# A change to a kernel

A Trainium2 kernel in Tile. Each change is traced through the code before it is run; then its result is given, and at the end why.

## The inputs

From the reference program:

~~~python
D_MODEL = 1024
BATCH = 1
SEQ = 2048
DEPTH = 1
HG_HEADS = 8
HG_DK = 128
HG_DV = D_MODEL // HG_HEADS
HG_CHUNK = 64
RET_HEADS = 8
RET_DV = D_MODEL // RET_HEADS
RET_DK = RET_DV // 2
RET_CHUNK = 128
ROPE_BASE = 10000.0
EPS = 1e-6
HG_Q = HG_HEADS * HG_DK
HG_V = HG_HEADS * HG_DV
RET_Q = RET_HEADS * RET_DK
RET_V = RET_HEADS * RET_DV
SPLITS = [HG_Q, HG_Q, HG_V, HG_V, RET_Q, RET_Q, RET_V, RET_V, D_MODEL, D_MODEL]
D_IN = sum(SPLITS)
kernel_name = "hybrid_hgrn2_retention_gated_block"
_drawn_inputs = setup_inputs
def setup_inputs(seed: int = 0) -> dict:
    key = jax.random.key(seed)
    ks = jax.random.split(key, 12)
    f32 = jnp.float32
    x = jax.random.normal(ks[0], (BATCH, SEQ, D_MODEL), f32)
    c = jax.random.normal(ks[1], (BATCH, D_MODEL), f32)
    norm_g = 1.0 + 0.05 * jax.random.normal(ks[2], (DEPTH, D_MODEL), f32)
    w_ada = 0.5 * D_MODEL ** -0.5 * jax.random.normal(ks[3], (DEPTH, D_MODEL, 3 * D_MODEL), f32)
    b_ada = 0.02 * jax.random.normal(ks[4], (DEPTH, 3 * D_MODEL), f32)
    w_in = D_MODEL ** -0.5 * jax.random.normal(ks[5], (DEPTH, D_MODEL, D_IN), f32)
    hg_lb_logits = 0.5 * jax.random.normal(ks[6], (DEPTH + 1, HG_Q), f32)
    hg_norm_g = 1.0 + 0.05 * jax.random.normal(ks[7], (DEPTH, HG_V), f32)
    ret_norm_g = 1.0 + 0.05 * jax.random.normal(ks[8], (DEPTH, RET_V), f32)
    w_out = D_MODEL ** -0.5 * jax.random.normal(ks[9], (DEPTH, D_MODEL, D_MODEL), f32)
    final_g = 1.0 + 0.05 * jax.random.normal(ks[10], (D_MODEL,), f32)
    return {"x": x, "c": c, "norm_g": norm_g, "w_ada": w_ada, "b_ada": b_ada,
            "w_in": w_in, "hg_lb_logits": hg_lb_logits, "hg_norm_g": hg_norm_g,
            "ret_norm_g": ret_norm_g, "w_out": w_out, "final_g": final_g}
def setup_inputs(seed=0):
    import zlib
    import numpy as np
    out = dict(_drawn_inputs(seed))
    spreads = {}
    factors = {'norm_g': 4.096, 'b_ada': 3.833, 'hg_lb_logits': 8.0, 'hg_norm_g': 8.0, 'ret_norm_g': 8.0}
    for name, (base, spread) in spreads.items():
        noise = np.random.default_rng([zlib.crc32(name.encode()), seed]).standard_normal(out[name].shape)
        drawn = base * np.exp(spread * noise) if base else spread * noise
        out[name] = __import__('jax').numpy.asarray(drawn.astype(out[name].dtype))
    for name, factor in factors.items():
        out[name] = (out[name] * factor).astype(out[name].dtype)
    return out
~~~

## The kernel

This version passes the check below. Parts that the changes do not touch are left out, as marked.

~~~python
from contextlib import ExitStack, contextmanager
from itertools import chain
import concourse.bass as bass
import concourse.tile as tile
from concourse import mybir
from concourse.masks import make_identity
from concourse._compat import with_exitstack
F32 = mybir.dt.float32
F32R = mybir.dt.float32r
I32 = mybir.dt.int32
U8 = mybir.dt.uint8
AF = mybir.ActivationFunctionType
ALU = mybir.AluOpType
AX = mybir.AxisListType
PSUM = bass.MemoryType.PSUM
DRAM = bass.MemoryType.DRAM
EPS = 1e-6
D = 1024
L = 2048
P = 128
KT = D // P
H = 8
NP = H // 2
SB = 1024
NSB = L // SB
BLK = 512
NBLK = SB // BLK
CH = SB // P
NQP = 4
NV = 8
NRAW = 2
RING = 9
NGA = 6
GAP = 9.0
NPD = 3
LAG = 4
@with_exitstack
def tile_hybrid(ctx: ExitStack, tc: tile.TileContext, a: dict, out: bass.AP):
    nc = tc.nc
    V, S, G = nc.vector, nc.scalar, nc.gpsimd
    class InOrder:
        def __init__(self):
            self.on = False
        def matmul(self, **kw):
            made = nc.tensor.matmul(**kw)
            return tc.keep_in_program_order(made) if self.on else made
        def transpose(self, **kw):
            made = nc.tensor.transpose(**kw)
            return tc.keep_in_program_order(made) if self.on else made
    PE = InOrder()
    cpool = ctx.enter_context(tc.tile_pool(name="cpool", bufs=1))
    hpool = ctx.enter_context(tc.tile_pool(name="hpool", bufs=1))
    wpool = ctx.enter_context(tc.tile_pool(name="wpool", bufs=1))
    upool = ctx.enter_context(tc.tile_pool(name="upool", bufs=1))
    dpool = ctx.enter_context(tc.tile_pool(name="dpool", bufs=1, space=DRAM))
    pp = ctx.enter_context(tc.tile_pool(name="pp", bufs=1, space=PSUM))
    def dense_ps(name):
        return pp.tile([P, 512], F32, name=name, tag="pd", bufs=NPD)
    small = {"o": 2, "lv": 1}
    def small_ps(name, tag):
        return pp.tile([P, 512], F32, name=name, tag=tag, bufs=small[tag])
    def const(name, shape, src, dt=F32):
        t = cpool.tile(shape, dt, name=name, tag=name)
        nc.sync.dma_start(out=t, in_=src)
        return t
    lates = []
    def const_(name, shape, src, dt=F32):
        t = cpool.tile(shape, dt, name=name, tag=name)
        lates.append((t, src))
        return t
    def late_consts():
        m32 = upool.tile([P, 512], I32, name="m32", tag="sg", bufs=3)
        nc.sync.dma_start(out=m32[:, 0:66], in_=a["msk"])
        G.tensor_copy(
            out=msk, in_=m32[:, 0:64].rearrange("p (l t) -> p l t", l=4).unsqueeze(2).broadcast_to([P, 4, 16, 16])
        )
        G.tensor_copy(out=dmsk, in_=m32[:, 64:66].unsqueeze(1).broadcast_to([P, 16, 2]))
        for t, src in lates:
            nc.sync.dma_start(out=t, in_=src)
    ident = cpool.tile([P, P], F32, name="ident", tag="ident")
    make_identity(nc, ident)
    mhalf = cpool.tile([P, 1], F32, name="mhalf", tag="mhalf")
    V.memset(mhalf, -0.5)
    ones = cpool.tile([P, P], F32, name="ones", tag="ones")
# ... lines 85 to 87 left out
    def rstd_of(dst, ss, width, n, eps=None):
        if eps is None:
            G.tensor_scalar(out=ss, in0=ss, scalar1=1.0 / n, scalar2=EPS, op0=ALU.mult, op1=ALU.add)
        else:
            V.scalar_tensor_tensor(out=ss, in0=ss, scalar=1.0 / n, in1=eps, op0=ALU.mult, op1=ALU.add)
        G.tensor_tensor(out=dst, in0=ss, in1=mhalf.broadcast_to([P, width]), op=ALU.pow)
    lbt = cpool.tile([P, 4 * H], F32, name="lbt", tag="lbt")
    lb = cpool.tile([P, H], F32, name="lb", tag="lb")
    omlb = cpool.tile([P, H], F32, name="omlb", tag="omlb")
# ... lines 97 to 104 left out
    sc = cpool.tile([P, KT], F32, name="sc", tag="sc")
# ... lines 106 to 112 left out
    def ada_load(kt):
        for i in range(2):
            if kt % 2 or not kt:
                was[kt, i] = hpool.tile([P, D], F32, name=f"wa{kt}_{i}", tag="h1", bufs=8)
            elif i == 0:
                both = upool.tile([P, 2049], F32, name=f"wa{kt}", tag="k", bufs=1)
                was[kt, 0], was[kt, 1] = both[:, 0:D], both[:, D : 2 * D]
            nc.sync.dma_start(out=was[kt, i], in_=a["w_ada"][kt, i])
    def ada_row_of_c():
        scb = hpool.tile([P, D], F32, name="scb", tag="h1", bufs=8)
        dgs = upool.tile([P, 2049], F32, name="dgs", tag="k", bufs=1)
        for i in range(2):
            dg = dgs[:, i * 512 : (i + 1) * 512]
            for k4 in range(4):
                kt = 4 * i + k4
                V.tensor_scalar(
                    out=dg[:, k4 * P : (k4 + 1) * P], in0=ident, scalar1=sc[:, kt : kt + 1], scalar2=None, op0=ALU.mult
                )
            ps = dense_ps(f"scp{i}")
            PE.matmul(out=ps, lhsT=ones, rhs=dg, start=True, stop=True)
            V.tensor_copy(out=scb[:, i * 512 : (i + 1) * 512], in_=ps)
        return scb
    def ada(kt, scb):
        m = cpool.tile([P, 2], F32, name=f"modp{kt}", tag=f"modp{kt}")
        for i in range(2):
            w = was[kt, i]
            V.tensor_tensor_reduce(
                out=w, in0=w, in1=scb, scale=1.0, scalar=bad[:, i * KT + kt : i * KT + kt + 1], op0=ALU.mult, op1=ALU.add,
                accum_out=m[:, i : i + 1],
            )
        V.tensor_tensor(out=m[:, 1:2], in0=m[:, 1:2], in1=ng[:, kt : kt + 1], op=ALU.mult)
        modp[kt], amul[kt] = m[:, 0:1], m[:, 1:2]
    def ada_row(j):
        acc = upool.tile([P, 512], F32, name=f"acc{j}", tag="qk", bufs=2)
        bg_ = upool.tile([P, 512], F32, name=f"gate{j}", tag="tr", bufs=3)
        nc.sync.dma_start(out=bg_, in_=a["bgate"][:, j * 512 : (j + 1) * 512].broadcast_to([P, 512]))
        for k2 in range(KT // 2):
            w = wpool.tile([P, 2, 512], F32, name=f"wg{j}_{k2}", tag="raw", bufs=NRAW)
            nc.sync.dma_start(out=w, in_=a["w_gate"][j, 2 * k2 : 2 * k2 + 2].rearrange("k p n -> p k n"))
            for i in range(2):
                kt = 2 * k2 + i
                if kt == 0:
                    V.tensor_scalar(out=acc, in0=w[:, i, :], scalar1=sc[:, 0:1], scalar2=None, op0=ALU.mult)
                else:
                    V.scalar_tensor_tensor(
                        out=acc, in0=w[:, i, :], scalar=sc[:, kt : kt + 1], in1=acc, op0=ALU.mult, op1=ALU.add
                    )
            yield
        for _ in range(3):
            yield
        ps = small_ps(f"gps{j}", "lv")
        PE.matmul(out=ps, lhsT=ones, rhs=acc, start=True, stop=True)
# ... lines 165 to 167 left out
    msk = cpool.tile([P, 4, 16, 16], U8, name="msk", tag="msk")
    dmsk = cpool.tile([P, 16, 2], U8, name="dmsk", tag="dmsk")
# ... lines 170 to 172 left out
    af = cpool.tile([P, 16, P], F32, name="af", tag="af")
    G.memset(af, 0.0)
    ad = cpool.tile([P, 16, 32], F32, name="ad", tag="ad")
    G.memset(ad, 0.0)
    state = [cpool.tile([P, P], F32, name=f"st{h}", tag=f"st{h}") for h in range(H)]
    rstate = [cpool.tile([P, P], F32, name=f"rs{p}", tag=f"rs{p}") for p in range(NP)]
    mT_dram = dpool.tile([H, P, L], F32, name="mT_dram", tag="mT_dram")
    class Background:
        def __init__(self):
            self.lanes = []
            self.side = []
            self.late = []
            self.since = 0.0
            self.beat = 0.0
            self.bursts = 0
            self.now = 0.0
            self.posts = []
            self.hold = None
        def burst(self):
            if self.hold is None:
                return self.one_burst()
            with tc.issue_after(self.hold):
                return self.one_burst()
# ... lines 196 to 213 left out
        def merges(self):
            for m in list(self.late):
                if m():
                    self.late.remove(m)
        def post(self, wait, fn):
            self.posts.append((self.now + wait, fn))
        def deliver(self, all_=False):
            for x in list(self.posts):
                if all_ or x[0] <= self.now:
                    self.posts.remove(x)
                    x[1]()
        def aside(self):
            done = False
            for g in list(self.side):
                try:
                    done = not next(g) or done
                except StopIteration:
                    self.side.remove(g)
                    done = True
            return done
        def tick(self, w):
            self.since += w
            self.beat += w
            self.now += w
            self.deliver()
            if self.beat >= 4.0:
                self.beat = 0.0
                self.aside()
            if self.since >= GAP:
                if self.burst():
                    self.since = 0.0
        def force(self):
            self.since = 0.0
            posted = len(self.posts) > 0
            self.deliver(True)
            return self.burst() | self.aside() | posted
        def drain(self):
            while self.force():
                pass
    bg = Background()
    held = {}
    def take(tag, cap):
        while held.get(tag, 0) >= cap:
            if not bg.force():
                raise RuntimeError(f"no {tag} is freed")
        held[tag] = held.get(tag, 0) + 1
    def give(tag, n=1):
        held[tag] -= n
    hts = {}
    def load_x(t, n=2, nm="xn"):
        halves = {}
        for i in range(2):
            for tt in range(t, t + n):
                halves[tt, i] = upool.tile([P, 512], F32, name=f"{nm}{tt}_{i}", tag="v", bufs=NV)
                nc.sync.dma_start(out=halves[tt, i], in_=a["x"][tt * P : (tt + 1) * P, i * 512 : (i + 1) * 512])
        return [[halves[tt, i] for i in range(2)] for tt in range(t, t + n)]
    def load_x2(t, xt):
        nc.sync.dma_start(out=xt, in_=a["x"][t * P : (t + 1) * P, :])
        return [xt[:, 0:512], xt[:, 512:1024]]
    def x_rstd(t, xt, nm, both=False):
        ss = upool.tile([P, 2], F32, name=f"xss{nm}", tag="ss", bufs=4)
        for i in range(2):
            sq = upool.tile([P, 512], F32, name=f"sq{nm}_{i}", tag=("sg", "tr")[both and i], bufs=3)
            if both and i:
                V.tensor_tensor_reduce(
                    out=sq, in0=xt[i], in1=xt[i], scale=1.0, scalar=0.0, op0=ALU.mult, op1=ALU.add,
                    accum_out=ss[:, i : i + 1],
                )
            else:
                S.activation(out=sq, in_=xt[i], func=AF.Square, accum_out=ss[:, i : i + 1])
        r = upool.tile([P, 2], F32, name=f"xr{nm}", tag="rr", bufs=4)
        V.tensor_tensor(out=r[:, 0:1], in0=ss[:, 0:1], in1=ss[:, 1:2], op=ALU.add)
        rstd_of(r[:, 0:1], r[:, 0:1], 1, D)
        return r[:, 0:1]
    def pair_h(nm, i):
        t = hpool.tile([P, 2, 512], F32R, name=nm, tag=f"h{i}", bufs=8)
        return t[:, 0, :], t[:, 1, :]
    def split_h(b, kt, pre, part=None):
        if part:
            hi, lo = hts[b, kt]
        else:
            hi, lo = hts[b, kt] = pair_h(f"h{b}_{kt}", b % 2)
        sl = slice(0, 512) if part is None else slice(part, part + 256)
        n = sl.stop - sl.start
        hi, lo = hi[:, sl], lo[:, sl]
        h32 = upool.tile([P, 512], F32, name=f"h32_{b}_{kt}_{sl.start}", tag="sg", bufs=3)[:, 0:n]
        S.activation(out=h32, in_=pre[:, 0:n], func=AF.Identity, scale=amul[kt], bias=modp[kt])
        S.activation(out=hi, in_=h32, func=AF.Copy)
        return V.tensor_tensor(out=lo, in0=h32, in1=hi, op=ALU.subtract)
    def first_tr(t0, xs, kt):
        ps = small_ps(f"xps{t0}_{kt}", "lv" if t0 else "o")
        for n, t in enumerate(range(t0, t0 + (2 if t0 else 4))):
            PE.transpose(
                out=ps[:, n * P : (n + 1) * P], in_=xs[t][kt // 4][:, (kt % 4) * P : (kt % 4 + 1) * P], identity=ident
            )
        return ps
    rbs = {}
    def block_r(b):
        rb = upool.tile([P, 512], F32, name=f"rb{b}", tag="qk", bufs=2)
        for t in range(4):
            xt = []
            for i in range(2):
                xt.append(upool.tile([P, 512], F32, name=f"xt{b}_{t}_{i}", tag="tr", bufs=3))
                nc.sync.dma_start(out=xt[i], in_=a["x"][(4 * b + t) * P : (4 * b + t + 1) * P, i * 512 : (i + 1) * 512])
            yield
            r = x_rstd(t, xt, f"b{b}_{t}")
            dg = upool.tile([P, P], F32, name=f"dgr{b}_{t}", tag="dgr", bufs=1)
            G.tensor_scalar(out=dg, in0=ident, scalar1=r, scalar2=None, op0=ALU.mult)
            yield
            yield
            yield
            ps = small_ps(f"rb{b}_{t}", "lv")
            PE.matmul(out=ps[:, 0:P], lhsT=ones, rhs=dg, start=True, stop=True)
            S.activation(out=rb[:, t * P : (t + 1) * P], in_=ps[:, 0:P], func=AF.Copy)
        rbs[b] = rb
    def block_h(b):
        xs = {}
        def load(kt):
            take("v", NV)
            xs[kt] = upool.tile([P, 512], F32, name=f"xT{b}_{kt}", tag="v", bufs=NV)
            nc.sync.dma_start(out=xs[kt], in_=a["x_t"][kt, :, b * BLK : (b + 1) * BLK])
        load(0)
        load(1)
        for kt in range(KT):
            while b not in rbs:
                yield True
            x = xs[kt]
            V.tensor_tensor(out=x, in0=x, in1=rbs[b], op=ALU.mult)
            give("v")
            split_h(b, kt, x)
            if kt + 2 < KT:
                load(kt + 2)
            yield
    wseq = []
    for sb in range(NSB):
        for p in range(NP):
            made = [(("a", sb, p), a["w_a"][p])]
            if p % 2 == 0:
                made.append((("b", sb, p), a["w_b"][p : p + 2]))
            made.insert(0 if sb == p == 0 else len(made), (("c", sb, p), a["w_c"][p]))
            wseq += made
            wseq.append((("d", sb, 2 * p), a["w_d"][2 * p]))
            wseq.append((("d", sb, 2 * p + 1), a["w_d"][2 * p + 1]))
    class Ring:
        def __init__(self):
            self.pairs = [(g, k2) for g in range(len(wseq)) for k2 in range(KT // 2)]
            self.raws = {}
            self.tiles = {}
            self.nraw = 0
            self.nsplit = 0
            self.nfree = 0
            self.ahead = NRAW
            self.lasts = []
        def load(self, upto):
            while self.nraw < min(upto, len(self.pairs)):
                g, k2 = self.pairs[self.nraw]
                key, src = wseq[g]
                w = wpool.tile([P, 2, 512], F32, name=f"w{key[0]}{g}_{k2}", tag="raw", bufs=NRAW)
                if key[0] == "b":
                    for j in range(2):
                        nc.sync.dma_start(out=w[:, :, j * 256 : (j + 1) * 256], in_=src[j, k2])
                else:
                    nc.sync.dma_start(out=w, in_=src[k2])
                self.raws[self.nraw] = w
                self.nraw += 1
        def pump(self, limit=RING):
            while self.nsplit < min(self.nfree + limit, KT * len(wseq)):
                i = self.nsplit
                key = wseq[i // KT][0]
                self.load(i // 2 + 1)
                w = self.raws[i // 2][:, i % 2, :]
                hi = wpool.tile([P, 512], F32R, name=f"wh{key[0]}{i}", tag="whi", bufs=RING)
                lo = wpool.tile([P, 512], F32R, name=f"wl{key[0]}{i}", tag="wlo", bufs=RING)
# ... lines 387 to 389 left out
                self.nsplit += 1
                self.load(self.nsplit // 2 + self.ahead)
        def release(self):
            self.nfree += 1
            self.pump()
    ring = Ring()
    def mm3(ps, lh, rh, first, last):
        PE.matmul(out=ps, lhsT=lh[0], rhs=rh[0], start=first, stop=False)
        PE.matmul(out=ps, lhsT=lh[0], rhs=rh[1], start=False, stop=False)
        return PE.matmul(out=ps, lhsT=lh[1], rhs=rh[0], start=False, stop=last)
    def group_tok(sb, key, c, nm):
        ps = dense_ps(f"{nm}_{sb * CH + c}")
        for kt in range(KT):
            tok_step(sb, key, c, ps, kt)
        return ps
    def group_two(sb, key, c, nm):
        pss = [dense_ps(f"{nm}_{sb * CH + c + i}") for i in range(2)]
        for kt in range(KT):
            for i in range(2):
                tok_step(sb, key, c + i, pss[i], kt)
        return pss
    def group_toks(sb, key, nm, c0=0, hook=None):
        for c in range(c0, CH - 2):
            yield c, group_tok(sb, key, c, nm)
        if hook:
            hook()
        yield from zip((CH - 2, CH - 1), group_two(sb, key, CH - 2, nm))
    def tok_step(sb, key, c, ps, kt):
        hh = hts[sb * NBLK + c // 4, kt]
        t = c % 4
        mm3(
            ps, (hh[0][:, t * P : (t + 1) * P], hh[1][:, t * P : (t + 1) * P]), ring.tiles[key, kt], kt == 0, kt == KT - 1
        )
        if c == CH - 1:
            ring.release()
        bg.tick(1.0)
    def group_ch(b, key, j, nm, last=False):
        ps = dense_ps(nm)
        for kt in range(KT):
            ws = ring.tiles[key, kt]
            mm3(
                ps,
# ... lines 432 to 436 left out
            if last:
                ring.release()
            bg.tick(1.0)
        return ps
    hdone, rdone = {}, {}
    us = {}
    NU = 2 * NBLK
    def unit_f(h, b, i, psf, f, k):
        sg = upool.tile([P, 512], F32, name=f"sgf{h}_{b}", tag="sg", bufs=3)
        S.activation(out=sg, in_=psf, func=AF.Sigmoid)
        if i == 0:
            V.memset(f[:, :, 512:513], 1.0)
        V.tensor_scalar(
            out=f[:, i, 0:512], in0=sg, scalar1=omlb[:, h : h + 1], scalar2=lb[:, h : h + 1], op0=ALU.mult, op1=ALU.add
        )
        V.tensor_scalar(
            out=k[:, i * 512 : (i + 1) * 512], in0=f[:, i, 0:512], scalar1=-1.0, scalar2=1.0, op0=ALU.mult, op1=ALU.add
        )
    def unit_q(h, b, i, psq, q):
        sg = upool.tile([P, 512], F32, name=f"sgq{h}_{b}", tag="sg", bufs=3)
        S.activation(out=sg, in_=psq, func=AF.Sigmoid)
        V.tensor_tensor(out=q[:, i * 512 : (i + 1) * 512], in0=psq, in1=sg, op=ALU.mult)
    def tree(p, sb, f, k, q):
        nm = f"{p}_{sb}"
        NC = 4 * NU
        f0 = upool.tile([P, NU], F32, name=f"f0{nm}", tag="f0", bufs=2)
# ... lines 463 to 466 left out
        qk0 = upool.tile([P, 32 * NU], F32, name=f"qk0{nm}", tag="qk0", bufs=1)
# ... lines 468 to 472 left out
        for li in range(7):
            m = 1 << li
            yield
            ps = small_ps(f"lv{nm}_{m}", "lv")
            qm, km = (z.rearrange("p (n two m) -> p n two m", two=2, m=m) for z in (q, kk))
# ... lines 478 to 484 left out
            if m < 16:
                for c in range(NC):
                    for u in range(4):
# ... lines 488 to 494 left out
                        )
            else:
                nr = 64 // m
                for n in range(NC * nr):
                    c, r0 = (n // nr, n % nr * 2 * m) if m < 64 else (n // 2, n % 2 * 64)
                    PE.matmul(
                        out=ps[r0 : r0 + m, c * m : (c + 1) * m], lhsT=km[:, n, 0, :], rhs=qm[:, n, 1, :],
                        start=True, stop=True,
                    )
            nb = 512 // (2 * m)
            t_cur = f[:, :, 1:513] if m == 1 else f[:, :, 0 : 2 * nb]
            tv = t_cur.rearrange("p j (n two) -> p j n two", two=2)
            qv = q.rearrange("p (j n two m) -> p j n two m", j=NU, two=2, m=m)[:, :, :, 1, :]
            kv = kk if m >= 16 else k[:, 1 : NU * 512 + 1]
            kv = kv.rearrange("p (j n two m) -> p j n two m", j=NU, two=2, m=m)[:, :, :, 0, :]
            V.tensor_tensor(out=qv, in0=qv, in1=tv[:, :, :, 0:1].broadcast_to([P, NU, nb, m]), op=ALU.mult)
# ... lines 511 to 526 left out
            elif m == 64:
                for u in range(2):
# ... lines 529 to 531 left out
                    )
            else:
                for r0 in range(0, P, 2 * m):
                    S.activation(
# ... lines 536 to 541 left out
        tl = upool.tile([P, NC], F32, name=f"tl{nm}", tag="tl", bufs=2)
# ... lines 543 to 546 left out
        for bb in range(NBLK):
            V.transpose(out=ff[:, bb * 1024 : (bb + 1) * 1024], in_=kk[:, bb * 1024 : (bb + 1) * 1024])
            dk = dpool.tile([P, 1024], F32, name=f"dk{nm}_{bb}", tag="dk", bufs=2 * NBLK)
            def fetch(bb=bb, dk=dk):
                for j in range(4):
                    nc.sync.dma_start(
                        out=placed[32 * j : 32 * j + 32, 8 * bb : 8 * bb + 8, :].rearrange("r c (i t) -> r c i t", i=4),
                        in_=dk.rearrange("(i r) (c j t) -> j r c i t", i=4, c=8, j=4)[j],
                    )
                age[bb] = bg.now
            def store(bb=bb, dk=dk, fetch=fetch):
                nc.sync.dma_start(out=dk, in_=ff[:, bb * 1024 : (bb + 1) * 1024])
                if bb == NBLK - 1:
                    give("f")
                bg.post(4.0, fetch)
            bg.post(5.0 + 2.0 * bb, store)
        for bb in range(NBLK):
            while bb not in age or bg.now < age[bb] + (9.0 if p or sb else 14.0):
                yield True
            us[p, sb * NBLK + bb] = (q, kk, tl, f0)
            yield
    def normed(pos, v, off, nm, gn, eps=None):
        ss = upool.tile([P, 2], F32, name=f"ss{nm}", tag="ss", bufs=4)
        rr = upool.tile([P, 2], F32, name=f"rr{nm}", tag="rr", bufs=4)
        junk = upool.tile([P, P], F32, name=f"jk{nm}", tag="jk", bufs=1)
        for i in range(2):
            S.activation(out=junk, in_=pos[i], func=AF.Square, accum_out=ss[:, i : i + 1])
        rstd_of(rr, ss, 2, P, eps)
        for i in range(2):
            V.scalar_tensor_tensor(
                out=v[:, off + i * P : off + (i + 1) * P], in0=pos[i], scalar=rr[:, i : i + 1],
                in1=gn[:, i * P : (i + 1) * P], op0=ALU.mult, op1=ALU.mult,
            )
    def hgrn_out(p, b0, vs, gn):
        scaled = set()
        def scale(b):
            if b and (p, b) in us and b not in scaled:
                for j in range(2):
                    st = state[2 * p + j]
                    V.tensor_scalar(out=st, in0=st, scalar1=us[p, b][3][:, b % NBLK * 2 + j : b % NBLK * 2 + j + 1], scalar2=None, op0=ALU.mult)
                scaled.add(b)
        for b in range(b0, b0 + NBLK):
            while (p, b) not in us:
                yield True
            if b and b not in scaled:
                scale(b)
                yield
            q, ktok, tl, f0 = us[p, b]
            for cc in range(4):
                gc = 4 * b + cc
                last = gc == L // P - 1
                while gc % CH >= len(vs):
                    yield True
                v = vs[gc % CH]
                po = small_ps(f"poh{p}_{gc}", "o" if rdone.get((p, b0 // NBLK * CH + CH - 1)) else "lv")
                for j in range(2):
                    c16 = 8 * (b % NBLK) + 4 * j + cc
# ... lines 604 to 611 left out
                if not last:
                    for j in range(2):
                        st, c16 = state[2 * p + j], 8 * (b % NBLK) + 4 * j + cc
                        x = po[:, (2 + j) * P : (3 + j) * P]
                        if gc == 0:
                            V.tensor_copy(out=st, in_=x)
                        else:
                            V.scalar_tensor_tensor(
                                out=st, in0=st, scalar=tl[:, c16 : c16 + 1], in1=x, op0=ALU.mult, op1=ALU.add
# ... lines 621 to 623 left out
                if cc == 3:
                    if b == b0 + NBLK - 1:
                        give("q")
                        give("k")
                    else:
                        scale(b + 1)
                yield
    sent_qk, turned_qk, rot = {}, {}, {}
    def rotate_products(p, gc, ps):
        nm = f"{p}_{gc}"
        qk = upool.tile([P, 512], F32, name=f"qk{nm}", tag="qk", bufs=2)
        tr = upool.tile([P, 512], F32, name=f"tr{nm}", tag="tr", bufs=3)
# ... lines 636 to 644 left out
    def rotate(p, gc, qk, tr):
# ... lines 646 to 651 left out
        kz = upool.tile([P, 256], F32, name=f"kz{nm}", tag="kz", bufs=3)
# ... lines 653 to 659 left out
        dm = dpool.tile([512, P], F32, name=f"qkT{nm}", tag="qkT", bufs=2 * CH)
        dz = dpool.tile([P, 256], F32, name=f"kz{nm}", tag="kzd", bufs=2 * CH)
        def send():
            for i in range(4):
                nc.sync.dma_start(
                    out=dm[:, 32 * i : 32 * i + 32].rearrange("(j a) t -> a j t", a=32),
                    in_=tr[32 * i : 32 * i + 32].rearrange("a (j t) -> a j t", t=32),
                )
            nc.sync.dma_start(out=dz, in_=kz)
            for w in range(2):
                sent_qk[p + w, gc] = (dm[256 * w : 256 * w + 256], dz[:, P * w : P * w + P])
                turned_qk[p + w, gc] = bg.now
        bg.post(4.0, send)
    def retention(p, sb, vs, gn, dT, go):
# ... lines 674 to 677 left out
        def fetch(n):
            g = g0 + n
            dm, dz = sent_qk[p, g]
            qks[n] = upool.tile([P, 2, P], F32, name=f"rqk{p}_{g}", tag="rqk", bufs=NQP)
            kzs[n] = upool.tile([P, P], F32, name=f"rkz{p}_{g}", tag="rkz", bufs=NQP)
            nc.sync.dma_start(out=qks[n], in_=dm.rearrange("(s p) t -> p s t", s=2))
            nc.sync.dma_start(out=kzs[n], in_=dz)
            age[n] = bg.now
        n = nf = 0
        while n <= CH:
            while nf < CH and nf <= n + 2 and turned_qk.get((p, g0 + nf), bg.now) < bg.now - 5.0:
                fetch(nf)
                nf += 1
            if not go or n > len(vs) or (n < CH and (n not in age or bg.now < age[n] + 6.0)):
                yield True
                continue
            m, g = n - 1, g0 + n - 1
            last = g == L // P - 1
            pt = pp.tile([P, 2, 512], F32, name=f"rt{p}_{g0 + n}", tag="rt", bufs=1)
# ... lines 697 to 709 left out
            if n < CH:
                scms[n] = upool.tile([P, 2, P], F32, name=f"scm{p}_{g0 + n}", tag="scm", bufs=2)
                V.tensor_tensor(out=scms[n], in0=pt[:, :, 0:P], in1=dT.rearrange("p (j t) -> p j t", j=2), op=ALU.mult)
            if n:
                if g == 0:
                    V.tensor_copy(out=rstate[p], in_=x)
                elif not last:
                    V.scalar_tensor_tensor(
                        out=rstate[p], in0=rstate[p], scalar=gC[:, p : p + 1], in1=x, op0=ALU.mult, op1=ALU.add
                    )
                yield "mid"
                for j in range(2):
                    PE.matmul(out=pos[j], lhsT=scms[m][:, j], rhs=vb[j], start=g == 0, stop=True)
                normed(pos, vs[m], 2 * P, f"r{p}_{g}", gn, epsx[:, h0 : h0 + 2])
                rdone[p, g] = True
            n += 1
            yield
    def gates(h, gc, ps):
        nm = f"{h}_{gc}"
        sg = upool.tile([P, 512], F32, name=f"sgg{nm}", tag="sg", bufs=3)
        S.activation(out=sg, in_=ps, func=AF.Sigmoid)
        take("ga", NGA)
        ga = upool.tile([P, 256], F32, name=f"ga{nm}", tag="ga", bufs=NGA)
        V.tensor_tensor(out=ga, in0=ps[:, 0:256], in1=sg[:, 0:256], op=ALU.mult)
        V.tensor_tensor(out=ga, in0=ga, in1=sg[:, 256:512], op=ALU.mult)
        return ga
    def merge(h, gc, ga, v):
        j = h % 2
        if not (hdone.get((h // 2, gc)) and rdone.get((h // 2, gc))):
            return False
        ov = v.rearrange("p (g j e) -> p g j e", g=2, j=2)[:, :, j, :]
# ... lines 741 to 746 left out
        def store():
            for i in range(4):
                t0 = gc * P + 32 * i
                nc.sync.dma_start(
                    out=mT_dram[h, :, t0 : t0 + 32].rearrange("(j a) t -> a j t", a=32),
                    in_=ga[32 * i : 32 * i + 32, P : 2 * P].rearrange("a (j t) -> a j t", t=32),
                )
            give("ga")
        bg.post(3.0, store)
        return True
    def do_pair(sb, p, hook):
        h0 = 2 * p
        vs = []
        def keep_v(c, ps):
            take("v", NV)
            v = upool.tile([P, 512], F32, name=f"v{p}_{sb * CH + c}", tag="v", bufs=NV)
            S.activation(out=v, in_=ps, func=AF.Copy)
            vs.append(v)
        go = []
        def start_ret():
            dT = upool.tile([P, 256], F32, name=f"dT{sb}_{p}", tag="dT", bufs=1)
            nc.sync.dma_start(out=dT, in_=a["dT"][:, h0 * P : (h0 + 2) * P])
            gn = upool.tile([P, 256], F32, name=f"gr{sb}_{p}", tag="gn1", bufs=1)
            nc.sync.dma_start(out=gn, in_=a["gn"][1, p : p + 1, :].broadcast_to([P, 256]))
            bg.lanes.insert(0, retention(p, sb, vs, gn, dT, go))
        def start_hgrn():
            gn = upool.tile([P, 256], F32, name=f"gh{sb}_{p}", tag="gn0", bufs=1)
            nc.sync.dma_start(out=gn, in_=a["gn"][0, p : p + 1, :].broadcast_to([P, 256]))
            bg.lanes.append(hgrn_out(p, sb * NBLK, vs, gn))
        def do_a(hook_last=None):
            for tag in "fkq":
                take(tag, 1)
            f = upool.tile([P, NU, 513], F32, name=f"f{p}_{sb}", tag="f", bufs=1)
            k = upool.tile([P, NU * 512 + 1], F32, name=f"k{p}_{sb}", tag="k", bufs=1)
            q = upool.tile([P, NU * 512], F32, name=f"q{p}_{sb}", tag="q", bufs=1)
            for bb in range(NBLK):
                b = sb * NBLK + bb
                for j in range(2):
                    h, i = h0 + j, 2 * bb + j
                    if hook_last and i == 2 * NBLK - 1:
                        hook_last()
                    unit_f(h, b, i, group_ch(b, ("a", sb, p), 2 * j, f"gf{h}_{b}"), f, k)
                    hook("a", 2 * i)
                    unit_q(h, b, i, group_ch(b, ("a", sb, p), 2 * j + 1, f"gq{h}_{b}", bb == NBLK - 1 and j == 1), q)
                    hook("a", 2 * i + 1)
            return tree(p, sb, f, k, q)
        def do_b(hook_last):
            if p % 2 == 0:
                made = []
                for c, ps in group_toks(sb, ("b", sb, p), f"gr{p}", 0, hook_last):
                    with tc.issue_after(ring.lasts[-3]):
                        made.append((p, sb * CH + c, *rotate_products(p, sb * CH + c, ps)))
                    if c != CH - 2:
                        with tc.issue_after(ring.lasts[-1]):
                            for m in made:
                                rotate(*m)
                        made = []
        def do_c():
            for c, ps in group_toks(sb, ("c", sb, p), f"gv{p}", len(vs)):
                keep_v(c, ps)
        if sb == 0 and p == 0:
            for pss in startup():
                for ps in pss:
                    keep_v(len(vs), ps)
        if p == 0:
            for nm in ("cos", "sin"):
                rot[nm] = upool.tile([P, 256], F32, name=f"{nm}{sb}", tag=nm, bufs=1)
                nc.sync.dma_start(out=rot[nm], in_=a[nm][:, sb * 256 : (sb + 1) * 256])
        if sb == 0 and p == 0:
            bg.lanes.append(do_a())
            bg.since = GAP - 4.0
            start_hgrn()
            do_b(start_ret)
            go.append(True)
            bg.since = GAP - 12.0
        else:
            made = do_a(start_ret if p % 2 else None)
            next(made)
            do_b(start_ret)
            bg.lanes.append(made)
            start_hgrn()
            go.append(True)
            bg.since = GAP - (8.0 if p % 2 else 12.0)
            do_c()
        for j in range(2):
            h = h0 + j
            for c, ps in group_toks(sb, ("d", sb, h), f"gg{h}"):
                gc = sb * CH + c
                ga = gates(h, gc, ps)
                bg.late.append(lambda h=h, gc=gc, ga=ga, c=c: merge(h, gc, ga, vs[c]))
                bg.merges()
                hook(f"g{j}", c)
    def steps(gen, n):
        for _ in range(n):
            if next(gen, None):
                raise RuntimeError("not ready")
    wod = {}
    def load_wo(nh):
        for k2 in range(KT // 2):
            w = wpool.tile([P, 2, 512], F32, name=f"wr{k2}_{nh}", tag="raw", bufs=NRAW)
            nc.sync.dma_start(out=w, in_=a["w_o"][k2, nh])
            for i in range(2):
                hi, lo = pair_h(f"wo{k2}_{nh}_{i}", nh)
                S.activation(out=hi, in_=w[:, i, :], func=AF.Copy)
                V.tensor_tensor(out=lo, in0=w[:, i, :], in1=hi, op=ALU.subtract)
                wod[2 * k2 + i, nh] = (hi, lo)
            yield
    mts = {}
    def out_m(t):
        mts[t] = []
        if t == 0:
            take("k", 1)
            pro["mr"] = upool.tile([P, 2049], F32, name="mr", tag="k", bufs=1)
        both = pro["mr"][:, t % 2 * 1024 : t % 2 * 1024 + 1024]
        for q4 in range(2):
            mr = both[:, q4 * 512 : (q4 + 1) * 512]
            nc.sync.dma_start(
                out=mr.rearrange("p (k t) -> p k t", t=P),
                in_=mT_dram[4 * q4 : 4 * q4 + 4, :, t * P : (t + 1) * P].rearrange("k p t -> p k t"),
            )
            hi = wpool.tile([P, 512], F32R, name=f"mh{t}_{q4}", tag="whi", bufs=RING)
            lo = wpool.tile([P, 512], F32R, name=f"ml{t}_{q4}", tag="wlo", bufs=RING)
            S.activation(out=hi, in_=mr, func=AF.Copy)
            V.tensor_tensor(out=lo, in0=mr, in1=hi, op=ALU.subtract)
            mts[t].append((hi, lo))
    pro = {}
    def hook(sb, p, g, c):
        if g == "a" and p == 0 and c < 4 and sb:
            if c == 0:
                pro["h"] = block_h(2 * sb + 1)
                while 2 * sb + 1 not in rbs:
                    bg.force()
            steps(pro["h"], 2)
        if g == "g0" and p == NP - 1 and sb + 1 < NSB and c == 0:
            bg.side.append(block_r(2 * sb + 2))
        if g == "g1" and p == NP - 1 and sb + 1 < NSB:
            if c == 0:
                bg.side.append(block_r(2 * sb + 3))
            if c == 3:
                pro["h"] = block_h(2 * sb + 2)
                while 2 * sb + 2 not in rbs:
                    bg.force()
            if c > 2:
                steps(pro["h"], (3, 3, 2, 0, 0)[c - 3])
        if g == "g1" and p == NP - 1 and sb == NSB - 1:
            if c == 0:
                pro["a"] = chain(ada_row(0), ada_row(1))
            steps(pro["a"], (4, 2, 3, 3)[c] if c < 4 else 1)
            if c == 3:
                pro["w"] = load_wo(0)
            if c > 3:
                steps(pro["w"], 1)
            if c == 6:
                out_m(0)
    @contextmanager
    def behind():
        traced = nc.cur_bb.bb.instructions
        with ExitStack() as order:
            for e in (mybir.EngineType.Activation, mybir.EngineType.DVE, mybir.EngineType.PE, mybir.EngineType.Pool):
                before = next((i for i in reversed(traced) if i.engine == e), None)
                if before is not None:
                    order.enter_context(tc.issue_after(before))
            yield
    def tile_steps(cs, pss, kt):
        wh, wl = ring.tiles[("c", 0, 0), kt]
        for n in range(3):
            for c in cs:
                hi, lo = (z[:, c % 4 * P : (c % 4 + 1) * P] for z in hts[c // 4, kt])
                PE.matmul(
                    out=pss[c], lhsT=(hi, hi, lo)[n], rhs=(wh, wl, wh)[n], start=n == 0 and kt == 0, stop=n == 2 and kt == KT - 1
                )
    def startup():
        xq = upool.tile([P, 2048], F32, name="xq", tag="q", bufs=1)
        xf = upool.tile([P, 2052], F32, name="xf", tag="f", bufs=1)
        at = [(xq, xf)[t // 2][:, t % 2 * 1024 : t % 2 * 1024 + 1024] for t in range(4)]
        xs = [load_x2(t, at[t]) for t in range(2)]
        ring.ahead = 1
        ada_load(0)
        xs += [load_x2(t, at[t]) for t in range(2, 4)]
        ring.load(1)
        ada_load(1)
        PE.on = True
        with behind():
            scb = ada_row_of_c()
        ada_load(2)
        xs += load_x(4)
        ring.load(2)
        ada_load(3)
        rs, tr = {}, {}
        def scale(t, i):
            S.activation(out=xs[t][i], in_=xs[t][i], func=AF.Copy, scale=rs[t])
        with behind():
            for t in range(4):
                rs[t] = x_rstd(t, xs[t], f"f{t}", True)
                scale(t, 0)
                if t == 1:
                    ada(0, scb)
            tr[0, 0] = first_tr(0, xs, 0)
            ring.pump(1)
            split_h(0, 0, tr[0, 0])
            ada(1, scb)
        pss = [dense_ps(f"gv0_{c}") for c in range(3)]
        pss.append(small_ps("gv0_3", "o"))
        two = pp.tile([P, 2, 512], F32, name="gv0_45", tag="rt", bufs=1)
        pss += [two[:, 0, :], two[:, 1, :]]
        for s in range(KT + LAG):
            k1 = s - LAG
            if s + 4 < KT:
                ada_load(s + 4)
            if s == KT - 1:
                xl = upool.tile([P, 2048], F32, name="xl", tag="q", bufs=1)
                xs += [load_x2(6 + i, xl[:, i * 1024 : i * 1024 + 1024]) for i in range(2)]
            with behind():
                if s + 1 < KT:
                    tr[0, s + 1] = first_tr(0, xs, s + 1)
                if -1 <= k1 < KT - 1:
                    tr[4, k1 + 1] = first_tr(4, xs, k1 + 1)
                if s < KT:
                    tile_steps(range(4), pss, s)
                if k1 >= 0:
                    tile_steps((4, 5), pss, k1)
            with behind():
                if s + 2 < KT:
                    ada(s + 2, scb)
                if s + 1 < KT:
                    ring.pump(s + 2)
                    split_h(0, s + 1, tr[0, s + 1])
                if -1 <= k1 < KT - 1:
                    split_h(1, k1 + 1, tr[4, k1 + 1], 0)
                if s < 2:
                    scale(2 * s, 1)
                    scale(2 * s + 1, 1)
                if s in (1, KT):
                    for t in range(4, 6) if s == 1 else range(6, 8):
                        rs[t] = x_rstd(t, xs[t], f"f{t}")
                if s in (2, KT + 1):
                    for t in range(4, 6) if s == 2 else range(6, 8):
                        scale(t, 0)
                        scale(t, 1)
            if s == KT - 1:
                yield pss[0:4]
        ring.ahead = NRAW
        tr[6, 0] = first_tr(6, xs, 0)
        with behind():
            split_h(1, 0, tr[6, 0], 256)
        yield pss[4:6]
        pss += [dense_ps(f"gv0_{c}") for c in (6, 7)]
        for kt in range(KT):
            if kt + 1 < KT:
                tr[6, kt + 1] = first_tr(6, xs, kt + 1)
                with behind():
                    split_h(1, kt + 1, tr[6, kt + 1], 256)
            tile_steps((6, 7), pss, kt)
            ring.release()
            bg.tick(2.0)
        with behind():
            late_consts()
        yield pss[6:8]
    for sb in range(NSB):
        for p in range(NP):
            do_pair(sb, p, lambda g, c: hook(sb, p, g, c))
    for _ in pro["a"]:
        pass
    pro["w"] = load_wo(1)
    fg = []
    fgs = upool.tile([P, 2052], F32, name="fgs", tag="f", bufs=1)
    for j in range(2):
        t = fgs[:, j * 512 : (j + 1) * 512]
        nc.sync.dma_start(out=t, in_=a["fg"][:, j * 512 : (j + 1) * 512].broadcast_to([P, 512]))
        fg.append(t)
    xts, sss = {}, {}
    def out_half(t, nh):
        if nh == 0:
            take("v", NV)
            take("v", NV)
            xts[t] = load_x(t, 1, "xo")[0]
            sss[t] = upool.tile([P, 2], F32, name=f"oss{t}", tag="ss", bufs=4)
        xt, ss = xts[t], sss[t]
        ps = dense_ps(f"ops{t}_{nh}")
        for kt in range(KT):
            hi, lo = mts[t][kt // 4]
            s0 = (kt % 4) * P
            mm3(ps, (hi[:, s0 : s0 + P], lo[:, s0 : s0 + P]), wod[kt, nh], kt == 0, kt == KT - 1)
            bg.tick(1.0)
        yt = upool.tile([P, 512], F32, name=f"y{t}_{nh}", tag="sg", bufs=3)
        V.tensor_tensor(out=yt, in0=ps, in1=gate[nh], op=ALU.mult)
        V.tensor_tensor(out=xt[nh], in0=xt[nh], in1=yt, op=ALU.add)
        S.activation(out=yt, in_=xt[nh], func=AF.Square, accum_out=ss[:, nh : nh + 1])
        if nh == 0:
            return
        r = upool.tile([P, 2], F32, name=f"or{t}", tag="rr", bufs=4)
        V.tensor_tensor(out=r[:, 0:1], in0=ss[:, 0:1], in1=ss[:, 1:2], op=ALU.add)
        rstd_of(r[:, 0:1], r[:, 0:1], 1, D)
        for i in range(2):
            V.scalar_tensor_tensor(out=xt[i], in0=xt[i], scalar=r[:, 0:1], in1=fg[i], op0=ALU.mult, op1=ALU.mult)
            nc.sync.dma_start(out=out[t * P : (t + 1) * P, i * 512 : (i + 1) * 512], in_=xt[i])
        give("v", 2)
    order = [(t, nh) for nh in range(2) for t in range(3)] + [(t, nh) for t in range(3, L // P) for nh in range(2)]
    for t, nh in order:
        while len(mts) < min(t + 3, L // P):
            if len(mts) == CH:
                bg.drain()
            out_m(len(mts))
        out_half(t, nh)
        if t < 2 and nh == 0:
            steps(pro["w"], 2)
    bg.drain()
def _constants():
    import numpy as np
    f = np.float32
    inv = (f(1.0) / np.power(f(10000.0), np.linspace(0.0, 1.0, 32, dtype=f))).astype(f)
    ang = (np.arange(L, dtype=f)[:, None] * inv[None, :]).astype(f).astype(np.float64)
    cos, sin = np.cos(ang).astype(f), np.sin(ang).astype(f)
    cos_t = cos.reshape(16, P, 32).transpose(1, 0, 2).reshape(P, 512)
    sin_t = sin.reshape(16, P, 32).transpose(1, 0, 2).reshape(P, 512)
    lg = np.log(1.0 - np.exp2(-5.0 - np.arange(H, dtype=np.float64)))
    idx = np.arange(P, dtype=np.float64)
    rel = idx[None, :] - idx[:, None]
    xi = np.exp(lg[:, None] * (idx + 1.0))
    dT = np.where(rel >= 0, 0.125 / xi[:, :, None], 0.0)
    dT = dT.transpose(1, 0, 2).reshape(P, H * P)
    epsx = (EPS / xi**2).T
    zeta = (np.exp(lg[:, None] * (P - 1.0 - idx)) * 0.125).T
    gC = np.repeat(np.exp(lg * P).reshape(NP, 2), 64, axis=1).T
    msk = []
    s = np.arange(P)[:, None] % 32
    for m in (1, 2, 4, 8):
        j = np.arange(16)
        t = ((j // m) * 2 * m + m + j % m)[None, :]
        a0 = t - t % (2 * m)
        msk.append(((s > a0) & (s <= a0 + m)) | ((s == a0) & (a0 % 16 == 0)))
    msk.append(s == np.array([[0, 16]]))
    c = {"cos": cos_t, "sin": sin_t, "dT": dT, "epsx": epsx, "zeta": zeta, "gC": gC}
    c = {k: np.ascontiguousarray(v.astype(f)) for k, v in c.items()}
    c["msk"] = np.ascontiguousarray(np.concatenate(msk, 1).astype(np.int32))
    return c
def _layout(x, c, norm_g, w_ada, b_ada, w_in, hg_lb_logits, hg_norm_g, ret_norm_g, w_out, final_g):
    import numpy as np
    def cols(o, n):
        return np.arange(o, o + n)
    w = np.asarray(w_in)[0]
    def tiles(idx, n):
        return w[:, idx].reshape(KT // 2, 2, P, n).transpose(0, 2, 1, 3)
    wa, wb, wc, wd = [], [], [], []
    for p in range(NP):
        h = (2 * p, 2 * p + 1)
        wa.append(tiles(np.concatenate([cols(o + P * j, P) for j in h for o in (1024, 0)]), 512))
        wb.append(tiles(np.concatenate([cols(o + 64 * j, 64) for o in (4096, 4608) for j in h]), 256))
        wc.append(tiles(np.concatenate([cols(o + P * j, P) for o in (2048, 5120) for j in h]), 512))
    for j in range(H):
        wd.append(tiles(np.concatenate([cols(o + P * j, P) for o in (3072, 6144, 7168, 8192)]), 512))
    def per_part(v):
        return np.asarray(v).reshape(-1, P).T
    b = np.asarray(b_ada)[0]
    wm = np.asarray(w_ada)[0].reshape(KT, P, 3, D)
    d = {
        "x": np.asarray(x)[0],
        "x_t": np.asarray(x)[0].T.reshape(KT, P, L),
        "c_t": per_part(c),
        "ng_t": per_part(norm_g),
        "bada_t": per_part(b[: 2 * D]),
        "bgate": b[None, 2 * D :],
        "w_ada": wm[:, :, :2, :].reshape(D, 2, KT, P).transpose(2, 1, 3, 0),
        "w_gate": wm[:, :, 2, :].reshape(KT, P, 2, 512).transpose(2, 0, 1, 3),
        "lb_t": per_part(hg_lb_logits),
        "w_a": np.stack(wa),
        "w_b": np.stack(wb),
        "w_c": np.stack(wc),
        "w_d": np.stack(wd),
        "w_o": np.asarray(w_out)[0].reshape(KT // 2, 2, P, 2, 512).transpose(0, 3, 2, 1, 4),
        "gn": np.stack([np.asarray(hg_norm_g).reshape(NP, 2 * P), np.asarray(ret_norm_g).reshape(NP, 2 * P)]),
        "fg": np.asarray(final_g)[None, :],
    }
    return {k: np.ascontiguousarray(v) for k, v in d.items()}
def kernel(**inputs):
    import concourse.bacc as _bacc
    import concourse.tile as _tile
    from concourse import mybir as _mybir
    from concourse.bass_utils import run_bass_kernel_spmd as _run
    arrays = {**_layout(**inputs), **_constants()}
    nc = _bacc.Bacc("TRN2", target_bir_lowering=False, num_devices=1)
    feeds, args = {}, {}
    for name, arr in arrays.items():
        feeds[f"in_{name}_dram"] = arr
        args[name] = nc.dram_tensor(f"in_{name}_dram", arr.shape, _mybir.dt.from_np(arr.dtype), kind="ExternalInput").ap()
    out = nc.dram_tensor("out_0_dram", (L, D), _mybir.dt.float32, kind="ExternalOutput").ap()
    with _tile.TileContext(nc) as tc:
        tile_hybrid(tc, args, out)
    r = _run(nc, [feeds], core_ids=[0])
    return r.results[0]["out_0_dram"].reshape(1, L, D)
~~~

## The check

Each version is built for the chip and then run in the instruction-level simulator with its race detector on. The run must end, and the outputs must be finite and agree with the reference within bounds. A version can fail by a data race, a semaphore race, a deadlock, NaN or inf, wrong values, a read of memory that it has not written, or a refusal by the build. The simulator fills memory that was never written with NaN and refuses most reads of bytes that still belong to an earlier tile. Tile gives a tile its slot at its first write; tiles of one tag take their slots in the order in which the code first writes them, while other ready work may be reordered; a deadlock over slots is found when the kernel is built.

## Change 1, to the kernel above

~~~diff
--- before.py
+++ after.py
@@ -929,8 +929,8 @@
         with behind():
             scb = ada_row_of_c()
         ada_load(2)
+        ring.load(2)
         xs += load_x(4)
-        ring.load(2)
         ada_load(3)
         rs, tr = {}, {}
         def scale(t, i):
@@ -953,16 +953,15 @@
             k1 = s - LAG
             if s + 4 < KT:
                 ada_load(s + 4)
-            if s == KT - 1:
-                xl = upool.tile([P, 2048], F32, name="xl", tag="q", bufs=1)
-                xs += [load_x2(6 + i, xl[:, i * 1024 : i * 1024 + 1024]) for i in range(2)]
+            if s == 1:
+                xs += load_x(6)
             with behind():
                 if s + 1 < KT:
                     tr[0, s + 1] = first_tr(0, xs, s + 1)
+                if s < KT:
+                    tile_steps(range(4), pss, s)
                 if -1 <= k1 < KT - 1:
                     tr[4, k1 + 1] = first_tr(4, xs, k1 + 1)
-                if s < KT:
-                    tile_steps(range(4), pss, s)
                 if k1 >= 0:
                     tile_steps((4, 5), pss, k1)
             with behind():
@@ -976,14 +975,12 @@
                 if s < 2:
                     scale(2 * s, 1)
                     scale(2 * s + 1, 1)
-                if s in (1, KT):
-                    for t in range(4, 6) if s == 1 else range(6, 8):
-                        rs[t] = x_rstd(t, xs[t], f"f{t}")
-                if s in (2, KT + 1):
-                    for t in range(4, 6) if s == 2 else range(6, 8):
-                        scale(t, 0)
-                        scale(t, 1)
-            if s == KT - 1:
+                for t in {1: (4, 5), 4: (6,), 5: (7,)}.get(s, ()):
+                    rs[t] = x_rstd(t, xs[t], f"f{t}")
+                for t in {2: (4, 5), 5: (6,), 6: (7,)}.get(s, ()):
+                    scale(t, 0)
+                    scale(t, 1)
+            if s == KT + LAG - 2:
                 yield pss[0:4]
         ring.ahead = NRAW
         tr[6, 0] = first_tr(6, xs, 0)
~~~

### Trace

1. The diff, hunk by hunk.
 - Hunk 1: `ring.load(2)` moves ahead of `xs += load_x(4)`. It touches the order of sync-queue DMAs and the tags `raw` and `v`.
 - Hunk 2a: the tile `xl` (tag `q`) filled at `s == KT - 1` goes away. `if s == 1: xs += load_x(6)` replaces it, so x rows 6 and 7 now sit in four [P, 512] tiles of tag `v` (`NV = 8`).
 - Hunk 2b: `tile_steps(range(4), pss, s)` is traced before `first_tr(4, xs, k1 + 1)`. It touches PE order and tag `lv`.
 - Hunk 3a: `x_rstd` and `scale` for t = 6, 7 move to s = 4, 5 and s = 5, 6.
 - Hunk 3b: `yield pss[0:4]` moves from s = 7 to s = KT + LAG - 2 = 10.

2. Hunk 1. Does the earlier ring load lack a slot? `ring.load(1)` has loaded pair 0 and `ring.load(2)` loads pair 1. That makes two tiles of `raw` with `bufs=NRAW`, which is 2, so both fit with no release. `load_x(4)` writes four fresh `v` tiles. Nothing read by either is written by the other. Closed.

3. Indices of the new loads. `xs` holds t = 0..3 from `load_x2` and 4, 5 from `load_x(4)`. At s = 1, `load_x(6)` returns two lists, for 6 and 7, so `xs[6]` and `xs[7]` exist before `x_rstd(6)` at s = 4. Each entry is `[half0, half1]`, each [P, 512], and `first_tr` reads `xs[t][kt // 4][:, (kt % 4) * P : ...]`, at most column 512. The squares go through `x_rstd` with `both=False`, two `sg` tiles each, with three buffers. `rs[6]` is set at s = 4 and used at s = 5; `rs[7]` is set at s = 5 and used at s = 6. The order of writer and reader holds.

4. Hunk 2b. `first_tr(4, xs, j)` takes `lv`, of which there is one buffer (`small = {"o": 2, "lv": 1}`). At s = 3, k1 = -1 and j = 0; at s = 4, j = 1, whose slot needs `split_h(1, 0, tr[4, 0], 0)`, traced at s = 3 in the second `behind()` block. At s = 10, k1 = 6 and j = 7, the last. `tile_steps(range(4))` at s needs `hts[0, s]`, split at s - 1, and `ring.tiles` pumped then. No operand of one comes from the other within the same s. Closed.

5. Hunk 3b. Does the later yield hold banks too long? `pss[0..2]` hold the three `pd` buffers, `pss[3]` an `o` buffer and `two` the `rt` buffer. The next `dense_ps` calls, `gv0_6` and `gv0_7`, are made after the loop and after both yields, by which time `keep_v` for 0..3 has been traced. No trace position between s = 7 and s = 10 asks for `pd` or `rt`. Closed.

6. Tag `v`, counted by slot. In the order of first writes: xn4_0, xn5_0, xn4_1, xn5_1 (four), then xn6_0, xn7_0, xn6_1, xn7_1 (eight). All eight slots are in use.
 Then `keep_v` writes v0..v3 at the s = 10 yield. Their slots come from xn4 and xn5: the last reads of those are `first_tr(4, xs, 7)`, traced at s = 10 before the yield. No PE step in that path depends on v0..v3, so these four get slots.
 `take("v", NV)` counts only 4 then, since `load_x` in the startup does not call `take`; it raises nothing and does not see the xn tiles.

7. Question: where do v4 and v5 get slots? After the loop the trace is: `tr[6, 0] = first_tr(6, xs, 0)`; `split_h(1, 0, tr[6, 0], 256)`; `yield pss[4:6]`, which traces `keep_v` for v4 and v5; then the kt loop with `first_tr(6, xs, kt + 1)` for 1..7.
 v0..v3 are read by the pair's background work and by `merge(h, gc, ga, vs[c])`, which is traced in the `("d", sb, h)` loop of `do_pair`, after the startup, so none of them is free. The other four slots hold xn6_0, xn7_0, xn6_1, xn7_1. xn6_0 and xn7_0 are read by `first_tr(6, xs, kt)` for kt = 0..3; xn6_1 and xn7_1 for kt = 4..7. The first release therefore comes after the transposes of kt = 3, traced after `keep_v` of v4. Trace order alone is not a cycle, so the rest of that path is needed.

8. The path to the transposes of kt = 3, by hand.
 - kt = 0: tr[6, 0] takes `lv`; `split_h(1, 0, ...)` on ACT frees it. It is traced before `keep_v` of v4, so it can run.
 - First trip of the loop: tr[6, 1] takes the one `lv` buffer. PE writes it. It is freed when `split_h(1, 1, tr[6, 1], 256)` has read it: `S.activation(out=h32, in_=pre[:, 0:n], ...)`, on ACT.
 - That call is inside `with behind():`, which finds `before = next((i for i in reversed(traced) if i.engine == e), None)` for ACT and enters `tc.issue_after(before)`. The last traced ACT instruction there is the activation of `keep_v` for v5, `S.activation(out=v, in_=ps, func=AF.Copy)`. So the split of kt = 1 may not be issued before v5's copy.
 - Second trip: tr[6, 2] needs `lv`, so it needs that split. tr[6, 3] comes after it under the same single buffer, and PE is kept in program order as well (`PE.on = True`).

9. The chain closes. v4's and v5's copies wait for slots of `v`; the first slots come from xn6_0 and xn7_0 after tr[6, 3]; tr[6, 3] waits for `lv` through tr[6, 2]; tr[6, 2] waits for the read of tr[6, 1] by the split of kt = 1; and that split is ordered behind v5's copy on ACT. Could the scheduler escape by moving the split ahead? The `issue_after` edge forbids it. Could v5 be given a slot before v4? Tiles of one tag are first written in code order, and no slot is free in any case. Could `lv` have a second buffer? `small` says 1.

10. Was the cycle absent before? With `xl` in tag `q`, x rows 6 and 7 held no `v` slot: after xn4 and xn5, the other four slots were open, and v4 and v5 had room. The move into `v` is what consumes that room.

11. Remaining places. Dropping `xl` leaves tag `q` with `xq` and then the `q` tile of `do_a`, an easier sequence. No new operand meets GpSimd with PSUM: `rstd_of` on Pool uses SBUF tiles. No unwritten bytes are read.
 The left-out lines of `ring.pump` and `retention` do not bear on the cycle.

12. Weighing. One fault stands: a cycle through eight `v` slots, one `lv` buffer and the ACT ordering edge. It holds on every schedule, and a slot deadlock is found when the kernel is built, before any value is computed. The forecast is a deadlock.

Verdict before the run: it deadlocks (chance of passing: 4 in 100).

### Result

The version deadlocked.

~~~text
DeadlockException: Deadlock detected!
Tile dT0_1_3125 (needed by I-3126, InstDMACopy from kernel.py::768) is waiting for a slot of tag 'dT' of pool 'upool' (bufs=1); all of that tag's slots are held by dT0_0_1640.
Tile gr0_1_3127 (needed by I-3128, InstDMACopy from kernel.py::770) is waiting for a slot of tag 'gn1' of pool 'upool' (bufs=1); all of that tag's slots are held by gr0_0_1642.
Tile gh0_1_3243 (needed by I-3244, InstDMACopy from kernel.py::774) is waiting for a slot of tag 'gn0' of pool 'upool' (bufs=1); all of that tag's slots are held by gh0_0_1103.
Tile cos1_9544 (needed by I-9545, InstDMACopy from kernel.py::814) is waiting for a slot of tag 'cos' of pool 'upool' (bufs=1); all of that tag's slots are held by cos0_825.
Tile sin1_9546 (needed by I-9547, InstDMACopy from kernel.py::814) is waiting for a slot of tag 'sin' of pool 'upool' (bufs=1); all of that tag's slots are held by sin0_827.
Tile f1_0_2942 (needed by I-2980, InstMemset from kernel.py::448) is waiting for a slot of tag 'f' of pool 'upool' (bufs=1); all of that tag's slots are held by f0_0_829.
Tile v0_4_663 (needed by I-664, InstActivation from kernel.py::763) is waiting for a slot of tag 'v' of pool 'upool' (bufs=8); all of that tag's slots are held by v0_0_642, v0_1_644, v0_2_646, v0_3_648, xn6_0_281, xn6_1_285, xn7_0_283, xn7_1_287.
Tile xps6_2_694 (needed by I-695, InstMatmult from kernel.py::48) is waiting for a slot of tag 'lv' of pool 'pp' (bufs=1); all of that tag's slots are held by xps6_1_669.
Tile wha10_707 (needed by I-709, InstActivation from kernel.py::387) is waiting for a slot of tag 'whi' of pool 'wpool' (bufs=9); all of that tag's slots are held by wha8_682, wha9_688, whc1_266, whc2_310, whc3_363, whc4_406, whc5_450, whc6_505, whc7_556.
Tile wa1_3_728 (needed by I-729, InstDMACopy from kernel.py::376) is waiting for a slot of tag 'raw' of pool 'wpool' (bufs=2); all of that tag's slots are held by wa1_1_686, wa1_2_692.
[cut]
~~~

## Trying a fix

Step 9 found it: v0_4 waits because v0_0 to v0_3 and the four xn6/xn7 halves hold all 8 'v' slots, while xps6_2 waits for 'lv' held by xps6_1. The two copies must be traced after the last transposes; the list is cut.

~~~diff
--- before.py
+++ after.py
@@ -987,5 +987,4 @@
         with behind():
             split_h(1, 0, tr[6, 0], 256)
-        yield pss[4:6]
         pss += [dense_ps(f"gv0_{c}") for c in (6, 7)]
         for kt in range(KT):
@@ -999,5 +998,5 @@
         with behind():
             late_consts()
-        yield pss[6:8]
+        yield pss[4:8]
     for sb in range(NSB):
         for p in range(NP):
~~~

With the yield moved, each split of rows 6 and 7 is ordered behind earlier splits only, so the transposes reach kt = 7 and free four 'v' slots for v4 to v7. Takes still total 8, and vs keeps its order. The 'rt' tile is held longer, but retention asks for it later; gv0_6 and gv0_7 use 'pd' buffers freed by v0 to v2. A second, hidden fault is the remaining risk, judged small. Chance of passing: 89 in 100.

The patched version passed the check.

The patched version passes, though not run on a chip; the run confirms the moved yield. The patch cures the fault and gives up tracing the v4 and v5 copies ahead of the loop. "must be traced after the last transposes" is too strong: both first halves are last read at kt = 3, so a yield inside the loop could serve. "behind earlier splits only" is false: the copy of v3 stands before the first split of rows 6 and 7, and the activations that `ring.release()` traces stand before later ones (the message names one, for `wha10`, at a left-out line).

## Why change 1 failed

A slot of a tag frees only after its tile's last read or write, and `behind()` orders what it traces on a compute engine after the last instruction traced before it on that engine. The first is Tile's rule, the code shows the second, and the build's refusal names the tiles that hold the slots. Before the change, `xl` in tag `q` kept rows 6 and 7 out of `v`, so neither copy waited for a transpose traced after it.

On a chip. The build stops while the instructions are being ordered, so no program exists and nothing reaches a chip.

The trace in hindsight. The cause was reached rightly. Steps 7, 8 and 9 decided it: the full tag, the edge that `behind()` adds, and the chain that joins them.

One detail in step 6 is false: "the last reads of those are `first_tr(4, xs, 7)`, traced at s = 10". That holds for `xn4_1` and `xn5_1`; `xn4_0` and `xn5_0` are last read by `first_tr(4, xs, 3)`, traced at s = 6. The conclusion stands, since v0 to v3 did get their slots.

The pass shows that no second fault that the check finds is left in the patched version.

To carry over. When tiles move into a slot-limited tag shared with later writes, count its holders at each write. Then follow the release of the next slot through other full tags and through ordering edges such as those of `issue_after`, to see whether it depends on an instruction ordered behind that write.
